# A change to a kernel

A Trainium2 kernel in raw Bass. Each change is traced through the code before it is run; then its result is given, and at the end why.

## The inputs

From the reference program:

~~~python
D_MODEL = 1024
BATCH = 1
SEQ = 512
DEPTH = 1
HEAD_DIM = 64
MOBA_HEADS = 8
MOBA_BLOCK = 256
MOBA_TOPK = 3
SWA_Q_HEADS = 8
SWA_KV_HEADS = 2
SWA_WINDOW = 128
N_REL_BUCKETS = 32
REL_MAX_DISTANCE = 2048
D_FF = 4 * D_MODEL
Q_CHUNK = 128
NORM_EPS = 1e-6
MOBA_WIDTH = MOBA_HEADS * HEAD_DIM
SWA_Q_WIDTH = SWA_Q_HEADS * HEAD_DIM
SWA_KV_WIDTH = SWA_KV_HEADS * HEAD_DIM
N_ATTN_HEADS = MOBA_HEADS + SWA_Q_HEADS
IN_WIDTH = 3 * MOBA_WIDTH + SWA_Q_WIDTH + 2 * SWA_KV_WIDTH + 2 * D_MODEL
kernel_name = "hybrid_moba_swa_gated_block"
_drawn_inputs = setup_inputs
def setup_inputs(seed: int = 0) -> dict:
    key = jax.random.key(seed)
    ks = jax.random.split(key, 20)
    f32 = jnp.float32
    nrm = lambda k, shape, s: jax.random.normal(k, shape, f32) * s
    return {
        "x": nrm(ks[0], (BATCH, SEQ, D_MODEL), 1.0),
        "rel_bias": nrm(ks[1], (N_REL_BUCKETS, N_ATTN_HEADS), 0.5),
        "g_mix": 1.0 + nrm(ks[2], (DEPTH, D_MODEL), 0.02),
        "w_in": nrm(ks[3], (DEPTH, D_MODEL, IN_WIDTH), D_MODEL ** -0.5),
        "b_gate": nrm(ks[4], (DEPTH, 2 * D_MODEL), 0.02),
        "q_norm_a": 1.0 + nrm(ks[5], (DEPTH, HEAD_DIM), 0.02),
        "k_norm_a": 1.0 + nrm(ks[6], (DEPTH, HEAD_DIM), 0.02),
        "q_norm_b": 1.0 + nrm(ks[7], (DEPTH, HEAD_DIM), 0.02),
        "k_norm_b": 1.0 + nrm(ks[8], (DEPTH, HEAD_DIM), 0.02),
        "sinks": nrm(ks[9], (DEPTH, SWA_Q_HEADS), 0.5),
        "w_branch_a": nrm(ks[10], (DEPTH, MOBA_WIDTH, D_MODEL), MOBA_WIDTH ** -0.5),
        "w_branch_b": nrm(ks[11], (DEPTH, SWA_Q_WIDTH, D_MODEL), SWA_Q_WIDTH ** -0.5),
        "w_out": nrm(ks[12], (DEPTH, D_MODEL, D_MODEL), D_MODEL ** -0.5),
        "g_ffn": 1.0 + nrm(ks[13], (DEPTH, D_MODEL), 0.02),
        "w_ff1": nrm(ks[14], (DEPTH, D_MODEL, D_FF), D_MODEL ** -0.5),
        "w_ff2": nrm(ks[15], (DEPTH, D_FF, D_MODEL), D_FF ** -0.5),
    }
def setup_inputs(seed=0):
    import zlib
    import numpy as np
    out = dict(_drawn_inputs(seed))
    spreads = {}
    factors = {'g_mix': 8.0,
     'b_gate': 8.0,
     'q_norm_a': 8.0,
     'k_norm_a': 8.0,
     'q_norm_b': 8.0,
     'k_norm_b': 8.0,
     'sinks': 29.841,
     'g_ffn': 8.669}
    for name, (base, spread) in spreads.items():
        noise = np.random.default_rng([zlib.crc32(name.encode()), seed]).standard_normal(out[name].shape)
        drawn = base * np.exp(spread * noise) if base else spread * noise
        out[name] = __import__('jax').numpy.asarray(drawn.astype(out[name].dtype))
    for name, factor in factors.items():
        out[name] = (out[name] * factor).astype(out[name].dtype)
    return out
~~~

## The kernel

This version passes the check below. Parts that the changes do not touch are left out, as marked.

~~~python
import numpy as np
import concourse.bass as bass
from concourse import mybir
from contextlib import ExitStack
D, S, HD, DFF = 1024, 512, 64, 4096
P = 128
KT = D // P
QT = S // P
NBUCKET, MAXDIST, WINDOW = 32, 2048, 128
EPS = 1e-6
MASK = -1e30
NH = 16
N_QKV, N_GATE, N_BRANCH, N_OUT = 18, 16, 8, 8
G_GATE = N_QKV
G_BRANCH = G_GATE + N_GATE
G_OUT = G_BRANCH + N_BRANCH
G_FF = G_OUT + N_OUT
CHUNKS = 4
PER_CHUNK = 16
N_SLABS = G_FF + CHUNKS * PER_CHUNK
LATE = G_BRANCH + 2
LOOP_FROM = LATE + 2
RAW, WS = 4, 2
FIRST = 2
WARM_UP = 10
QKV_KIND = ["k", "q", "q", "v", "q", "v", "q", "v"] + ["k", "q"] * 4 + ["v"] * 2
QKV_TILE = [0, 1, 2, 0, 3, 1, 4, 2] + [5, 9, 6, 10, 7, 11, 8, 12] + [3, 4]
FIRST_A = 8
Y_B, Y_A = 1, 9
C_MIX, C_FFN, C_BGATE, C_NORM, C_SINK, N_PAR = 0, 8, 16, 32, 36, 44
T_A, T_B, N_TAB = 0, 640, 1024
STEPS = 4 * NH // 2
def norm_column(slab):
    return C_NORM + (0 if slab < FIRST_A else 2) + (QKV_KIND[slab] == "q")
def build(nc, x_t, slabs, params, table, onehot, tab_dram, out):
    F32, R = mybir.dt.float32, mybir.dt.float32r
    ALU, ACT = mybir.AluOpType, mybir.ActivationFunctionType
    ctx = ExitStack()
    with ctx:
        def sb(name, shape, dt):
            return ctx.enter_context(nc.sbuf_tensor(name, shape, dt))
        def sem(name):
            return ctx.enter_context(nc.semaphore(name))
        w_raw = sb("w_raw", [P, RAW, D], F32)
        w_hi, w_lo = sb("w_hi", [P, WS, D], R), sb("w_lo", [P, WS, D], R)
        x_hi, x_lo = sb("x_hi", [P, KT, S], R), sb("x_lo", [P, KT, S], R)
        qk_hi, qk_lo = sb("qk_hi", [P, 13, S], R), sb("qk_lo", [P, 13, S], R)
        v_parts = sb("v_parts", [P, 5, QT, 4, HD], R)
        store = sb("store", [P, 16, S], F32)
        pt_hi, pt_lo = sb("pt_hi", [P, QT, S], R), sb("pt_lo", [P, QT, S], R)
        y_both = sb("y_both", [P, S], F32)
        probs = sb("probs", [P, 4, S], F32)
        bias_m = sb("bias_m", [P, 4, S], F32)
        r_all = sb("r_all", [P, S], F32)
        ident = sb("ident", [P, P], F32)
# ... lines 56 to 58 left out
        softmax = sb("softmax", [P, 3, 8], F32)
        neg, den, rec = (softmax[:, j, :] for j in range(3))
        bank = [ctx.enter_context(nc.psum_tensor(f"bank{i}", [P, 512], F32)) for i in range(8)]
# ... lines 62 to 74 left out
        tmp_a, tmp_b = probs[:, 0, :], probs[:, 1, :]
        arrived = [sem(f"slab_arrived{i}") for i in range(RAW)]
# ... lines 77 to 81 left out
        out_stored = sem("out_stored")
        const_ready, ident_ready = sem("const_ready"), sem("ident_ready")
        par_ready = sem("par_ready")
        w_hi_ready, w_lo_ready = sem("w_hi_ready"), sem("w_lo_ready")
        slab_done = sem("slab_done")
        acc_read = sem("acc_read")
# ... lines 88 to 100 left out
        scores_done, max_ready = sem("scores_done"), sem("max_ready")
# ... lines 102 to 110 left out
        x1_hi_ready, x1_lo_ready = sem("x1_hi_ready"), sem("x1_lo_ready")
        x1sq_ready, x1sum_ready = sem("x1sq_ready"), sem("x1sum_ready")
        ms2_done, ms2_ready, r2_ready = sem("ms2_done"), sem("ms2_ready"), sem("r2_ready")
        relu_ready, u_hi_ready, u_lo_ready = sem("relu_ready"), sem("u_hi_ready"), sem("u_lo_ready")
        scaled_ready, rest_sum_ready = sem("scaled_ready"), sem("rest_sum_ready")
        out_ready = sem("out_ready")
        half_done = sem("half_done")
        def qk_count(slab):
            return sum(kind != "v" for kind in QKV_KIND[:slab])
        def v_count(slab):
            return sum(kind == "v" for kind in QKV_KIND[:slab])
        def read(g):
            return g - N_QKV + 1
        def acc(g):
            return bank[(0, 1, 2, 6, 7)[g % 5]]
        def is_v(g):
            return QKV_KIND[g] == "v"
        N_QK, N_V = qk_count(N_QKV), v_count(N_QKV)
        def key_tiles(i, qt):
            return QT - 1 - qt, min(2, qt + 1) if i < 8 else qt + 1
        HEADS = [slice(0, HD), slice(HD, P)]
# ... lines 132 to 156 left out
        def y_part(i):
            return store[0:HD, 14 + i % 2, :] if i < NH - 4 else bias_m[0:HD, i % 2, :]
        HALF_TOKENS = [slice(0, S // 2), slice(S // 2, S)]
        def load_first(engine, g):
            engine.dma_start(w_raw[:, g, 0:FIRST * P], slabs[g][:, 0:FIRST * P]).then_inc(first_arrived[g], 16)
        def load_rest(engine, g):
            engine.dma_start(w_raw[:, g, FIRST * P:D], slabs[g][:, FIRST * P:D]).then_inc(arrived[g], 16)
        block = ctx.enter_context(nc.Block())
        @block.sync
        def _(sp):
# ... lines 167 to 189 left out
            for g in range(2, G_FF):
# ... lines 191 to 203 left out
                load_slab(g)
            with sp.Fori(0, CHUNKS) as c:
                for k in range(PER_CHUNK):
                    g = sp.snap(c * PER_CHUNK + (G_FF + k))
                    sp.wait_ge(w_lo_ready, c * PER_CHUNK + (G_FF + k - RAW))
                    sp.dma_start(w_raw[:, (G_FF + k) % RAW, :],
                                 slabs[bass.ds(g, 1)].rearrange("a p n -> (a p) n")
                                 ).then_inc(arrived[(G_FF + k) % RAW], 16)
            for n in range(KT - 1):
                sp.wait_ge(out_ready, n + 1)
                sp.dma_start(out[n], store[:, 8 + n, :]).then_inc(out_stored, 16)
            for h, part in enumerate(HALF_TOKENS):
                sp.wait_ge(out_ready, KT + h)
                sp.dma_start(out[KT - 1][:, part], store[:, 8 + KT - 1, part]).then_inc(out_stored, 16)
            sp.wait_ge(out_stored, 16 * (KT + 1))
        @block.gpsimd
        def _(pool):
# ... lines 221 to 224 left out
            def split_lo(g, count, lots=1):
                pool.wait_ge(w_hi_ready, count)
                pool.tensor_tensor(w_lo[:, g % WS, :], w_raw[:, g % RAW, :],
                                   w_hi[:, g % WS, :].bitcast(F32), ALU.subtract).then_inc(w_lo_ready, lots)
# ... lines 229 to 239 left out
            def y_lo(p):
                pool.wait_ge(y_hi_ready, p + 1)
                pool.tensor_tensor(qk_lo[:, y_tile(p), :], y_both[:, :], qk_hi[:, y_tile(p), :].bitcast(F32),
                                   ALU.subtract).then_inc(y_lo_ready, 1)
# ... lines 244 to 258 left out
            with pool.Fori(0, (N_SLABS - LOOP_FROM) // RAW) as c:
                for k in range(RAW):
                    split_lo(LOOP_FROM + k, c * RAW + (LOOP_FROM + k + 3))
        @block.scalar
        def _(act):
            def split_hi(g, c=None):
                at = 0 if c is None else c * PER_CHUNK
                act.wait_ge(arrived[g % RAW], 16 * (g // RAW + 1) + (0 if c is None else c * (16 * PER_CHUNK // RAW)))
                if g >= WS:
                    act.wait_ge(slab_done, at + (g - WS + 1))
                act.activation(w_hi[:, g % WS, :], w_raw[:, g % RAW, :], ACT.Copy).then_inc(w_hi_ready, 1)
            def hi_part(g, part, loaded):
                act.wait_ge(loaded, 16)
                act.activation(w_hi[:, g, part], w_raw[:, g, part], ACT.Copy).then_inc(w_hi_ready, 1)
# ... lines 273 to 399 left out
            for n in range(N_OUT):
# ... lines 401 to 404 left out
                if n >= 3:
                    act.wait_ge(x1sum_ready, n - 2)
                act.activation((tmp_a, tmp_b)[n % 2] if n else r_all[:, :], store[:, n, :],
                               ACT.Square).then_inc(x1sq_ready, 1)
            def up(j, c, last=False):
                g = G_FF + j
                at = c * PER_CHUNK
                act.wait_ge(slab_done, at + (g + 1))
                act.activation(tmp_a, bank[g % 2][:, :], ACT.Relu).then_inc(relu_ready, 1)
                if isinstance(c, int):
                    split_hi(g + 2 + c * PER_CHUNK)
                else:
                    split_hi(g + 2, c)
                act.wait_ge(acc_read, at + read(g))
                act.activation(x_hi[:, j, :], tmp_b, ACT.Copy).then_inc(u_hi_ready, 1)
            act.wait_ge(x1sum_ready, N_OUT - 1)
            with act.Fori(0, CHUNKS - 1) as c:
                for j in range(8):
                    up(j, c)
                for n in range(8):
                    split_hi(G_FF + 8 + n + 2, c)
            for j in range(8):
                up(j, CHUNKS - 1)
            for n in range(6):
                split_hi(N_SLABS - 8 + n + 2)
        @block.vector
        def _(dve):
# ... lines 432 to 581 left out
            def y_lo(p):
                dve.wait_ge(y_hi_ready, p + 1)
                dve.tensor_tensor(qk_lo[:, y_tile(p), :], y_both[:, :], qk_hi[:, y_tile(p), :].bitcast(F32),
                                  ALU.subtract).then_inc(y_lo_ready, 1)
# ... lines 586 to 623 left out
            for n in range(N_OUT):
# ... lines 625 to 629 left out
                dve.memset(store[:, 8 + n, :], 0.0)
# ... lines 631 to 635 left out
                if n:
                    dve.wait_ge(x1sq_ready, n + 1)
                    if n > 1:
                        dve.wait_ge(x1sum_ready, n - 1)
                    dve.tensor_tensor(r_all[:, :], r_all[:, :], (tmp_a, tmp_b)[n % 2],
                                      ALU.add).then_inc(x1sum_ready, 1)
            def up(j, c):
                g = G_FF + j
                dve.wait_ge(relu_ready, c * 8 + (j + 1))
                if j:
                    dve.wait_ge(u_lo_ready, c * 8 + j)
                dve.tensor_tensor(tmp_b, tmp_a, tmp_a, ALU.mult).then_inc(acc_read, 1)
                dve.wait_ge(u_hi_ready, c * 8 + (j + 1))
                dve.tensor_tensor(x_lo[:, j, :], tmp_b, x_hi[:, j, :].bitcast(F32),
                                  ALU.subtract).then_inc(u_lo_ready, 1)
            with dve.Fori(0, CHUNKS - 1) as c:
                for j in range(8):
                    up(j, c)
                for n in range(8):
                    g = G_FF + 8 + n
                    dve.wait_ge(slab_done, c * PER_CHUNK + (g + 1))
                    dve.tensor_tensor(store[:, 8 + n, :], bank[g % 2][:, :], store[:, 8 + n, :],
                                      ALU.add).then_inc(acc_read, 1)
            dve.wait_ge(ms2_done, 1)
            dve.tensor_scalar(r_all[:, :], bank[6][:, :], EPS, None, ALU.add).then_inc(ms2_ready, 1)
            dve.wait_ge(ms2_ready, 1)
            dve.reciprocal(r_all[:, :], r_all[:, :]).then_inc(r2_ready, 1)
            for j in range(8):
                up(j, CHUNKS - 1)
            for n in range(8):
                g = N_SLABS - 8 + n
                o = store[:, 8 + n, :]
                dve.wait_ge(r2_ready, 1)
                dve.tensor_tensor(o, o, r_all[:, :], ALU.mult).then_inc(scaled_ready, 1)
                dve.wait_ge(scaled_ready, n + 1)
                dve.tensor_tensor(o, o, store[:, n, :], ALU.add).then_inc(rest_sum_ready, 1)
                dve.wait_ge(rest_sum_ready, n + 1)
                for h, part in enumerate(HALF_TOKENS if n == 7 else [slice(0, S)]):
                    if n < 7 or h:
                        dve.wait_ge(slab_done, g + 1)
                    else:
                        dve.wait_ge(half_done, 1)
                    if n:
                        dve.wait_ge(out_ready, n)
                    dve.tensor_tensor(tmp_a[:, part], bank[2 if h else g % 2][:, part], r_all[:, part],
                                      ALU.mult).then_inc(acc_read, 1)
                    dve.wait_ge(acc_read, read(g) + h)
                    dve.tensor_tensor(o[:, part], tmp_a[:, part], o[:, part], ALU.add).then_inc(out_ready, 1)
        @block.tensor
        def _(pe):
            def products(out_, pairs, start, stop):
                last = None
                for a, (wh, wl, xh, xl) in enumerate(pairs):
                    first, end = start and a == 0, stop and a == len(pairs) - 1
                    pe.matmul(out_, wh, xh, start=first, stop=False)
                    pe.matmul(out_, wh, xl, start=False, stop=False)
                    last = pe.matmul(out_, wl, xh, start=False, stop=end)
                return last
            def weight(g, kt):
                c = slice(P * kt, P * kt + P)
                return w_hi[:, g % WS, c], w_lo[:, g % WS, c]
            def slab_part(g, acc, moving, kts, start=True, stop=True):
                return products(acc[:, :], [weight(g, kt) + moving(kt) for kt in kts], start, stop)
            def from_x(kt):
                return x_hi[:, kt, :], x_lo[:, kt, :]
# ... lines 701 to 737 left out
            def mean_square(total, out_):
                return pe.matmul(out_[:, :], ones[:, :].to_broadcast([P, P]), total, start=True, stop=True)
# ... lines 740 to 744 left out
            AFTER = {(3, 0): 0, (3, 2): 1, (3, 7): 2, (5, 3): 3}
# ... lines 746 to 891 left out
            def out_part(n, kts):
                g = G_OUT + n
                if kts[0] == 0:
                    pe.wait_ge(w_lo_ready, g)
                    if n >= 2:
                        pe.wait_ge(acc_read, read(g - 2))
                for kt in kts:
                    if n == 0:
                        pe.wait_ge(m_lo_ready, kt + 1)
                    last = slab_part(g, bank[5 + n % 2], from_x, [kt], kt == 0, kt == KT - 1)
                if kts[-1] == KT - 1:
                    last.then_inc(slab_done, 1)
            out_part(0, range(KT - 1))
# ... lines 905 to 907 left out
            for n in range(2, N_OUT):
                out_part(n, range(KT))
            def feed_forward(c, last_chunk=False):
                at = c * PER_CHUNK
                for j in range(8):
                    g = G_FF + j
                    pe.wait_ge(w_lo_ready, at + g)
                    pe.wait_ge(acc_read, at + read(g - 2))
                    for kt in range(KT):
                        if j == 0:
                            pe.wait_ge(x1_lo_ready, kt + 1)
                        last = slab_part(g, bank[g % 2], from_qk, [kt], kt == 0, kt == KT - 1)
                    last.then_inc(slab_done, 1)
                for n in range(8):
                    g = G_FF + 8 + n
                    pe.wait_ge(w_lo_ready, at + g)
                    pe.wait_ge(acc_read, at + read(g - 2))
                    if last_chunk and n == 7:
                        for part, b, done in zip(HALF_TOKENS, (g % 2, 2), (half_done, slab_done)):
                            last = products(bank[b][:, part], [weight(g, kt) + tuple(a[:, part] for a in from_x(kt))
                                                                   for kt in range(KT)], True, True)
                            last.then_inc(done, 1)
                        break
                    for kt in range(KT):
                        if n == 0:
                            pe.wait_ge(u_lo_ready, c * 8 + (kt + 1))
                        last = slab_part(g, bank[g % 2], from_x, [kt], kt == 0, kt == KT - 1)
                    last.then_inc(slab_done, 1)
            with pe.Fori(0, CHUNKS - 1) as c:
                feed_forward(c)
            pe.wait_ge(x1sum_ready, N_OUT - 1)
            mean_square(r_all[:, :], bank[6]).then_inc(ms2_done, 1)
            feed_forward(CHUNKS - 1, True)
# ... lines 941 to 949 left out
    for at, n, limit in ((T_A, T_B, S), (T_B, N_TAB - T_B, WINDOW)):
        d = np.arange(n) - (P - 1)
        row = np.where((d >= 0) & (d < limit), rel_bucket(d), NBUCKET)
        hot[row, at + np.arange(n)] = 1.0
    return hot
def as_slabs(w):
    n = w.shape[1] // P
    return w.reshape(KT, P, n, P).transpose(2, 1, 0, 3).reshape(n, P, D)
def kernel(**inputs):
# ... lines 959 to 964 left out
    at = np.cumsum([0, wa, wa, wa, wa, 2 * HD, 2 * HD, D])
# ... lines 966 to 974 left out
    ff1 = as_slabs(a["w_ff1"][0]).reshape(CHUNKS, 8, P, D)
    ff2 = np.stack([as_slabs(w) for w in a["w_ff2"][0].reshape(CHUNKS, D, D)])
    slabs = np.concatenate([as_slabs(w_qkv), as_slabs(w_branch), as_slabs(a["w_out"][0]),
                            np.concatenate([ff1, ff2], axis=1).reshape(CHUNKS * PER_CHUNK, P, D)])
    def columns(v):
        return v.reshape(-1, P).T
    def twice(v):
        return np.tile(v.reshape(-1, 1), (2, 1))
    params = np.concatenate(
        [columns(a["g_mix"]), columns(a["g_ffn"]), columns(a["b_gate"]), twice(a["k_norm_b"]),
         twice(a["q_norm_b"]), twice(a["k_norm_a"]), twice(a["q_norm_a"]),
         np.tile(a["sinks"].reshape(1, 8)[:, order_b], (P, 1))], axis=1)
# ... lines 987 to 994 left out
    aps = [nc.dram_tensor(k, v.shape, F32, kind="ExternalInput").ap() for k, v in arrays.items()]
    tab_dram = nc.dram_tensor("tab_dram", (NH, N_TAB), F32, kind="Internal").ap()
    out = nc.dram_tensor("out", (KT, P, S), F32, kind="ExternalOutput").ap()
    build(nc, *aps, tab_dram, out)
    r = run_bass_kernel_spmd(nc, [arrays], core_ids=[0])
    return r.results[0]["out"].reshape(D, S).T.reshape(1, S, D)
~~~

## The check

Each version is built for the chip and then run in the instruction-level simulator with its race detector on. The run must end, and the outputs must be finite and agree with the reference within bounds. A version can fail by a data race, a semaphore race, a deadlock, NaN or inf, wrong values, a read of memory that it has not written, or a refusal by the build. The simulator fills memory that was never written with NaN and refuses most reads of bytes that still belong to an earlier tile. The race detector takes semaphore waits and drains, with what follows from them, as order. Queue order serves between TensorE's matmuls and transposes, except in the row-tile case below; on another engine it does not order a compute instruction's write after an earlier compute instruction's read, whatever the distance. It also counts as data races, when nothing orders them, two engines on one PSUM bank and 32-partition quadrant, reads included; two matmuls from different row tiles of one tiling mode into one bank and quadrant; and two Pool instructions in which different Q7 cores both read or both write the same 16 partitions, the cores being counted from each operand's start partition. A wait on an engine's compute instruction covers its earlier compute instructions. Most reads of SBUF or PSUM bytes last written under another tensor's name are refused, padding included.

## Change 1, to the kernel above

~~~diff
--- before.py
+++ after.py
@@ -15,11 +15,12 @@
 G_BRANCH = G_GATE + N_GATE
 G_OUT = G_BRANCH + N_BRANCH
 G_FF = G_OUT + N_OUT
-CHUNKS = 4
-PER_CHUNK = 16
-N_SLABS = G_FF + CHUNKS * PER_CHUNK
+CHUNKS, TILES = 8, 4
+N_FF = CHUNKS * TILES
+G_DOWN = G_FF + N_FF
+N_SLABS = G_DOWN + N_FF
 LATE = G_BRANCH + 2
-LOOP_FROM = LATE + 2
+AHEAD = 7
 RAW, WS = 4, 2
 FIRST = 2
 WARM_UP = 10
@@ -29,6 +30,17 @@
 Y_B, Y_A = 1, 9
 C_MIX, C_FFN, C_BGATE, C_NORM, C_SINK, N_PAR = 0, 8, 16, 32, 36, 44
 T_A, T_B, N_TAB = 0, 640, 1024
+B11, B12, B21, B22 = range(4)
+PRODUCTS = 7
+X_BANK, Z_BANK, Y_BANK = 0, 2, 4
+BANK_OF = [X_BANK, Z_BANK, Y_BANK, X_BANK, Z_BANK, Y_BANK, Z_BANK]
+READ_LAST = [3, 6, 5, 0, 1, 2, 4]
+OPENS = (0, 1, 2)
+SUM_OF = [None, 1, 3, 0, 3, 1, 2]
+SLOT = [0, 1, 2, 3, 0, 1, 2]
+FREED_BY = [4, 5, 6, 3, 0, 1, 2]
+U_ORDER = [0, 4, 1, 2, 3, 5, 6]
+T_UNITS, B_UNITS = (1, 2, 4, 6), (0, 3, 5)
 STEPS = 4 * NH // 2
 def norm_column(slab):
     return C_NORM + (0 if slab < FIRST_A else 2) + (QKV_KIND[slab] == "q")
@@ -39,15 +51,22 @@
     with ctx:
         def sb(name, shape, dt):
             return ctx.enter_context(nc.sbuf_tensor(name, shape, dt))
+        def two(name, shape):
+            at = nc.sbuf_base
+            first = sb(name, shape, R)
+            return first, nc.alloc_sbuf_tensor_at(name + "_again", shape, F32, offset=at)
         def sem(name):
             return ctx.enter_context(nc.semaphore(name))
         w_raw = sb("w_raw", [P, RAW, D], F32)
         w_hi, w_lo = sb("w_hi", [P, WS, D], R), sb("w_lo", [P, WS, D], R)
-        x_hi, x_lo = sb("x_hi", [P, KT, S], R), sb("x_lo", [P, KT, S], R)
-        qk_hi, qk_lo = sb("qk_hi", [P, 13, S], R), sb("qk_lo", [P, 13, S], R)
+        x_hi, x_hi_again = two("x_hi", [P, KT, S])
+        x_lo, x_lo_again = two("x_lo", [P, KT, S])
+        qk_hi, qk_hi_again = two("qk_hi", [P, 13, S])
+        qk_lo, qk_lo_again = two("qk_lo", [P, 13, S])
         v_parts = sb("v_parts", [P, 5, QT, 4, HD], R)
         store = sb("store", [P, 16, S], F32)
-        pt_hi, pt_lo = sb("pt_hi", [P, QT, S], R), sb("pt_lo", [P, QT, S], R)
+        pt_hi = sb("pt_hi", [P, QT, S], R)
+        pt_lo, pt_lo_again = two("pt_lo", [P, QT, S])
         y_both = sb("y_both", [P, S], F32)
         probs = sb("probs", [P, 4, S], F32)
         bias_m = sb("bias_m", [P, 4, S], F32)
@@ -73,6 +92,28 @@
         hot = probs[0:NBUCKET + 1, 0:2, :].rearrange("p a n -> p (a n)")
         tabw = probs[0:NBUCKET + 1, 2, 0:NH]
         tmp_a, tmp_b = probs[:, 0, :], probs[:, 1, :]
+        def flat(block):
+            return block.rearrange("p a n -> p (a n)")
+        v_block = [v_parts[:, j, :, :, :].rearrange("p t a d -> p (t a d)") for j in range(5)]
+        raw_b = [flat(bias_m[:, 0:2, :]), flat(bias_m[:, 2:4, :]),
+                 flat(qk_hi_again[:, 8:10, :]), flat(qk_hi_again[:, 10:12, :])]
+        t_1, t_2 = flat(qk_lo_again[:, 8:10, :]), flat(qk_lo_again[:, 10:12, :])
+        unit_from = [raw_b[B11], t_2, t_1, raw_b[B21], raw_b[B12], raw_b[B22], t_2]
+        unit_hi = v_block[0:4]
+        unit_lo = [v_block[4], flat(pt_hi[:, 0:2, :]), flat(pt_hi[:, 2:4, :]), flat(pt_lo[:, 0:2, :])]
+        u_raw = probs
+        def u_block(row, part):
+            return u_raw[:, row:row + 3:2, S // 2 * part:S // 2 * (part + 1)]
+        def halves(tile):
+            return tile.rearrange("p (a n) -> p a n", a=2)
+        a11, a12, a21, a22 = u_block(0, 0), u_block(1, 0), u_block(0, 1), u_block(1, 1)
+        s_2, s_3 = halves(x_lo_again[:, 7, :]), halves(x_hi_again[:, 7, :])
+        s_4 = halves(y_both[:, :])
+        u_from = [a11, s_2, a21, a12, s_3, s_4, a22]
+        sums = [[store[:, 2 * j + m, :] for m in range(2)] for j in range(4)]
+        common = [pt_lo_again[:, 2 + m, :] for m in range(2)]
+        x1_rows = store[:, 8:16, :].rearrange("p (t a) n -> p t (a n)", a=2)
+        ms2, r2 = softmax[:, 0, 0:QT], softmax[:, 1, 0:QT]
         arrived = [sem(f"slab_arrived{i}") for i in range(RAW)]
         x_arrived = [sem(f"x_arrived{i}") for i in range(KT)]
         par_arrived = sem("par_arrived")
@@ -109,12 +150,16 @@
         m_hi_ready, m_lo_ready = sem("m_hi_ready"), sem("m_lo_ready")
         x2_arrived = [sem(f"x2_arrived{i}") for i in range(KT)]
         x1_hi_ready, x1_lo_ready = sem("x1_hi_ready"), sem("x1_lo_ready")
-        x1sq_ready, x1sum_ready = sem("x1sq_ready"), sem("x1sum_ready")
-        ms2_done, ms2_ready, r2_ready = sem("ms2_done"), sem("ms2_ready"), sem("r2_ready")
-        relu_ready, u_hi_ready, u_lo_ready = sem("relu_ready"), sem("u_hi_ready"), sem("u_lo_ready")
-        scaled_ready, rest_sum_ready = sem("scaled_ready"), sem("rest_sum_ready")
+        x1t_done, x1_rows_ready, zero_ready = sem("x1t_done"), sem("x1_rows_ready"), sem("zero_ready")
+        ms2_ready, r2_ready = sem("ms2_ready"), sem("r2_ready")
+        relu_ready, u_ready, s_ready = sem("relu_ready"), sem("u_ready"), sem("s_ready")
+        u_hi_ready, u_lo_ready = sem("u_hi_ready"), sem("u_lo_ready")
+        b_arrived = [sem(f"b_arrived{i}") for i in range(4)]
+        t_ready, t_lo_ready, b_lo_ready = sem("t_ready"), sem("t_lo_ready"), sem("b_lo_ready")
+        unit_hi_ready = sem("unit_hi_ready")
+        product_done, sum_read = sem("product_done"), sem("sum_read")
+        rest_sum_ready = sem("rest_sum_ready")
         out_ready = sem("out_ready")
-        half_done = sem("half_done")
         def qk_count(slab):
             return sum(kind != "v" for kind in QKV_KIND[:slab])
         def v_count(slab):
@@ -156,7 +201,20 @@
             return bank[2] if e else bank[7]
         def y_part(i):
             return store[0:HD, 14 + i % 2, :] if i < NH - 4 else bias_m[0:HD, i % 2, :]
-        HALF_TOKENS = [slice(0, S // 2), slice(S // 2, S)]
+        def unit_count(k, c):
+            return c * PRODUCTS + (k + 1)
+        def u_count(k, c):
+            return c * PRODUCTS + (U_ORDER.index(k) + 1)
+        def product_count(k, m, c):
+            return c * (2 * PRODUCTS) + (2 * PRODUCTS + 2 * k + m + 1)
+        def freed_count(k, c):
+            return product_count(FREED_BY[k], 1, c) - (2 * PRODUCTS if FREED_BY[k] >= k else 0)
+        def sum_at(k, m):
+            return common[m] if k == 0 else sums[SUM_OF[k]][m]
+        def tokens(j, m):
+            return m + 2 * (j // 2)
+        def x1_part(j, m):
+            return store[:, 8 + 2 * tokens(j, m) + j % 2, :]
         def load_first(engine, g):
             engine.dma_start(w_raw[:, g, 0:FIRST * P], slabs[g][:, 0:FIRST * P]).then_inc(first_arrived[g], 16)
         def load_rest(engine, g):
@@ -187,7 +245,14 @@
             load_rest(sp, 1)
             sp.dma_start(hot, onehot).then_inc(tab_arrived, 16)
             sp.dma_start(tabw[0:NBUCKET, :], table).then_inc(tab_arrived, 16)
-            for g in range(2, G_FF):
+            def load_down(b, src):
+                sp.dma_start(raw_b[b], src).then_inc(b_arrived[b], 16)
+            def slab_of(c, g):
+                if isinstance(c, int):
+                    return slabs[c * TILES + g]
+                at = sp.snap(c * TILES + g)
+                return slabs[bass.ds(at, 1)].rearrange("a p n -> (a p) n")
+            for g in range(2, G_FF + AHEAD):
                 if g == 16:
                     sp.wait_ge(tab_copied, 2)
                     sp.dma_start(tab_dram, tab).then_inc(tab_stored, 16)
@@ -201,21 +266,35 @@
                     n = g - G_BRANCH - 6
                     sp.wait_ge(acc_read, read(G_BRANCH + n))
                     sp.dma_start(store[:, n, :], x_t[n]).then_inc(x2_arrived[n], 16)
+                if G_OUT + 5 <= g < G_OUT + 9:
+                    if g == G_OUT + 5:
+                        sp.wait_ge(max_ready, 2 * STEPS)
+                        sp.wait_ge(slab_done, G_OUT)
+                    b = (B11, B12, B22, B21)[g - G_OUT - 5]
+                    load_down(b, slabs[G_DOWN + b])
                 load_slab(g)
-            with sp.Fori(0, CHUNKS) as c:
-                for k in range(PER_CHUNK):
-                    g = sp.snap(c * PER_CHUNK + (G_FF + k))
-                    sp.wait_ge(w_lo_ready, c * PER_CHUNK + (G_FF + k - RAW))
-                    sp.dma_start(w_raw[:, (G_FF + k) % RAW, :],
-                                 slabs[bass.ds(g, 1)].rearrange("a p n -> (a p) n")
-                                 ).then_inc(arrived[(G_FF + k) % RAW], 16)
-            for n in range(KT - 1):
+            def load_up(j, c):
+                src = slab_of(c, G_FF + j)
+                sp.wait_ge(w_lo_ready, c * TILES + (G_FF + j - RAW))
+                sp.dma_start(w_raw[:, (G_FF + j) % RAW, :], src).then_inc(arrived[(G_FF + j) % RAW], 16)
+            def reload(b, k, c):
+                src = slab_of(c, G_DOWN + TILES + b)
+                sp.wait_ge(product_done, product_count(k, 1, c))
+                load_down(b, src)
+            def loads(c, ups):
+                for j in ups:
+                    load_up(j, c)
+                reload(B11, 2, c)
+                reload(B12, 4, c)
+                reload(B22, 5, c)
+                reload(B21, 5, c)
+            with sp.Fori(0, CHUNKS - 2) as c:
+                loads(c, range(AHEAD, AHEAD + TILES))
+            loads(CHUNKS - 2, [AHEAD])
+            for n, (j, m) in enumerate((j, m) for j in (0, 3, 1, 2) for m in range(2)):
                 sp.wait_ge(out_ready, n + 1)
-                sp.dma_start(out[n], store[:, 8 + n, :]).then_inc(out_stored, 16)
-            for h, part in enumerate(HALF_TOKENS):
-                sp.wait_ge(out_ready, KT + h)
-                sp.dma_start(out[KT - 1][:, part], store[:, 8 + KT - 1, part]).then_inc(out_stored, 16)
-            sp.wait_ge(out_stored, 16 * (KT + 1))
+                sp.dma_start(out[tokens(j, m)][:, S * (j % 2):S * (j % 2 + 1)], sums[j][m]).then_inc(out_stored, 16)
+            sp.wait_ge(out_stored, 16 * 8)
         @block.gpsimd
         def _(pool):
             pool.memset(ident[:, :], 0.0).then_inc(ident_ready, 1)
@@ -256,16 +335,39 @@
                     y_lo(step // 4 - 2)
             split_lo(G_BRANCH + 1, G_BRANCH + 4)
             split_lo(LATE + 1, LATE + 4)
-            with pool.Fori(0, (N_SLABS - LOOP_FROM) // RAW) as c:
-                for k in range(RAW):
-                    split_lo(LOOP_FROM + k, c * RAW + (LOOP_FROM + k + 3))
+            for n in range(N_OUT):
+                split_lo(LATE + 2 + n, LATE + 5 + n)
+            def zero(n):
+                pool.wait_ge(x1t_done, n + 1)
+                pool.wait_ge(x1_lo_ready, n + 1)
+                pool.memset(store[:, n, :], 0.0).then_inc(zero_ready, 1)
+            for n in range(LATE + 2 + N_OUT, G_FF + 3):
+                split_lo(n, n + 3)
+                zero(n - LATE - 2 - N_OUT)
+            for n in range(G_FF + 3 - LATE - 2 - N_OUT, KT):
+                zero(n)
+            def up_lo(j, c):
+                split_lo(G_FF + j, c * TILES + (G_FF + j + 3))
+            def down_lo(k, c):
+                pool.wait_ge(unit_hi_ready, unit_count(k, c))
+                pool.tensor_tensor(unit_lo[SLOT[k]], unit_from[k], unit_hi[SLOT[k]].bitcast(F32),
+                                   ALU.subtract).then_inc(b_lo_ready, 1)
+            def chunk_lows(c, last=False):
+                down_lo(0, c)
+                up_lo(3, c)
+                down_lo(3, c)
+                for j in () if last else (4, 5, 6):
+                    up_lo(j, c)
+                down_lo(5, c)
+            with pool.Fori(0, CHUNKS - 1) as c:
+                chunk_lows(c)
+            chunk_lows(CHUNKS - 1, True)
         @block.scalar
         def _(act):
-            def split_hi(g, c=None):
-                at = 0 if c is None else c * PER_CHUNK
-                act.wait_ge(arrived[g % RAW], 16 * (g // RAW + 1) + (0 if c is None else c * (16 * PER_CHUNK // RAW)))
+            def split_hi(g, c=0):
+                act.wait_ge(arrived[g % RAW], 16 * (g // RAW + 1) + c * (16 * TILES // RAW))
                 if g >= WS:
-                    act.wait_ge(slab_done, at + (g - WS + 1))
+                    act.wait_ge(slab_done, c * TILES + (g - WS + 1))
                 act.activation(w_hi[:, g % WS, :], w_raw[:, g % RAW, :], ACT.Copy).then_inc(w_hi_ready, 1)
             def hi_part(g, part, loaded):
                 act.wait_ge(loaded, 16)
@@ -397,36 +499,78 @@
                     gate(n + 1)
                 act.wait_ge(m_ready, n + 1)
                 act.activation(x_hi[:, n, :], tmp_a, ACT.Copy).then_inc(m_hi_ready, 1)
+            def x1_rows_copy(n):
+                act.wait_ge(x1t_done, n + 1)
+                act.activation(x1_rows[:, :, P * n:P * n + P], bank[n % 5][:, :].rearrange("p (t n) -> p t n", t=QT),
+                               ACT.Copy).then_inc(x1_rows_ready, 1)
             for n in range(N_OUT):
                 act.wait_ge(acc_read, read(G_OUT + n))
                 act.activation(qk_hi[:, n, :], store[:, n, :], ACT.Copy,
                                scale=par[:, C_FFN + n:C_FFN + n + 1]).then_inc(x1_hi_ready, 1)
                 split_hi(G_OUT + n + 2)
-                if n >= 3:
-                    act.wait_ge(x1sum_ready, n - 2)
-                act.activation((tmp_a, tmp_b)[n % 2] if n else r_all[:, :], store[:, n, :],
-                               ACT.Square).then_inc(x1sq_ready, 1)
-            def up(j, c, last=False):
-                g = G_FF + j
-                at = c * PER_CHUNK
-                act.wait_ge(slab_done, at + (g + 1))
-                act.activation(tmp_a, bank[g % 2][:, :], ACT.Relu).then_inc(relu_ready, 1)
-                if isinstance(c, int):
-                    split_hi(g + 2 + c * PER_CHUNK)
+                if n:
+                    x1_rows_copy(n - 1)
+            def relu(j, c):
+                act.wait_ge(slab_done, c * TILES + (G_FF + j + 1))
+                act.activation(u_raw[:, j % TILES, :], bank[7 - j % 2][:, :], ACT.Relu).then_inc(relu_ready, 1)
+            def square(j, c):
+                act.wait_ge(relu_ready, c * TILES + (j + 1))
+                u = u_raw[:, j % TILES, :]
+                act.activation(u, u, ACT.Square).then_inc(u_ready, 1)
+            def down_hi(k, c):
+                if k in T_UNITS:
+                    act.wait_ge(t_ready, c * 4 + {1: 2, 2: 1, 4: 3, 6: 4}[k])
                 else:
-                    split_hi(g + 2, c)
-                act.wait_ge(acc_read, at + read(g))
-                act.activation(x_hi[:, j, :], tmp_b, ACT.Copy).then_inc(u_hi_ready, 1)
-            act.wait_ge(x1sum_ready, N_OUT - 1)
+                    act.wait_ge(b_arrived[{0: B11, 3: B21, 5: B22}[k]], c * 16 + 16)
+                act.wait_ge(product_done, freed_count(k, c))
+                act.activation(unit_hi[SLOT[k]], unit_from[k], ACT.Copy).then_inc(unit_hi_ready, 1)
+            def u_part_hi(k, c):
+                if k in (1, 2, 4, 5):
+                    act.wait_ge(s_ready, c * 4 + {4: 1, 2: 2, 1: 3, 5: 4}[k])
+                else:
+                    act.wait_ge(u_ready, c * TILES + (3 if k == 0 else 4))
+                act.activation(halves(x_hi[:, k, :]), u_from[k], ACT.Copy).then_inc(u_hi_ready, 1)
+            def chunk(c, last=False):
+                down_hi(0, c)
+                down_hi(1, c)
+                down_hi(2, c)
+                relu(1, c)
+                split_hi(G_FF + 3, c)
+                square(1, c)
+                down_hi(3, c)
+                relu(2, c)
+                if not last:
+                    split_hi(G_FF + 4, c)
+                square(2, c)
+                u_part_hi(0, c)
+                u_part_hi(4, c)
+                relu(3, c)
+                square(3, c)
+                for k in U_ORDER[2:]:
+                    u_part_hi(k, c)
+                if not last:
+                    split_hi(G_FF + 5, c)
+                    split_hi(G_FF + 6, c)
+                down_hi(4, c)
+                if not last:
+                    act.wait_ge(u_lo_ready, c * PRODUCTS + PRODUCTS)
+                    relu(4, c)
+                    square(4, c)
+                down_hi(5, c)
+                down_hi(6, c)
+            relu(0, 0)
+            split_hi(G_FF + 2)
+            square(0, 0)
+            x1_rows_copy(KT - 1)
+            act.wait_ge(x1_rows_ready, KT)
+            for t in range(QT):
+                if t:
+                    act.wait_ge(ms2_ready, t)
+                act.activation(flat(u_raw[:, 2:4, :]), x1_rows[:, t, :], ACT.Square,
+                               accum_out=ms2[:, t:t + 1]).then_inc(ms2_ready, 1)
             with act.Fori(0, CHUNKS - 1) as c:
-                for j in range(8):
-                    up(j, c)
-                for n in range(8):
-                    split_hi(G_FF + 8 + n + 2, c)
-            for j in range(8):
-                up(j, CHUNKS - 1)
-            for n in range(6):
-                split_hi(N_SLABS - 8 + n + 2)
+                chunk(c)
+            chunk(CHUNKS - 1, True)
         @block.vector
         def _(dve):
             dve.memset(ones[:, :], 1.0 / D).then_inc(const_ready, 1)
@@ -627,60 +771,114 @@
                 dve.wait_ge(x2_arrived[n], 16)
                 dve.tensor_tensor(store[:, n, :], bank[5 + n % 2][:, :], store[:, n, :],
                                   ALU.add).then_inc(acc_read, 1)
-                dve.memset(store[:, 8 + n, :], 0.0)
                 dve.wait_ge(x1_hi_ready, n + 1)
                 dve.scalar_tensor_tensor(out=qk_lo[:, n, :], in0=store[:, n, :],
                                          scalar=par[:, C_FFN + n:C_FFN + n + 1],
                                          in1=qk_hi[:, n, :].bitcast(F32), op0=ALU.mult,
                                          op1=ALU.subtract).then_inc(x1_lo_ready, 1)
-                if n:
-                    dve.wait_ge(x1sq_ready, n + 1)
-                    if n > 1:
-                        dve.wait_ge(x1sum_ready, n - 1)
-                    dve.tensor_tensor(r_all[:, :], r_all[:, :], (tmp_a, tmp_b)[n % 2],
-                                      ALU.add).then_inc(x1sum_ready, 1)
-            def up(j, c):
-                g = G_FF + j
-                dve.wait_ge(relu_ready, c * 8 + (j + 1))
-                if j:
-                    dve.wait_ge(u_lo_ready, c * 8 + j)
-                dve.tensor_tensor(tmp_b, tmp_a, tmp_a, ALU.mult).then_inc(acc_read, 1)
-                dve.wait_ge(u_hi_ready, c * 8 + (j + 1))
-                dve.tensor_tensor(x_lo[:, j, :], tmp_b, x_hi[:, j, :].bitcast(F32),
+            def weight_sums(c):
+                dve.wait_ge(b_arrived[B11], c * 16 + 16)
+                dve.wait_ge(b_arrived[B12], c * 16 + 16)
+                dve.tensor_tensor(t_1, raw_b[B12], raw_b[B11], ALU.subtract).then_inc(t_ready, 1)
+                dve.wait_ge(b_arrived[B22], c * 16 + 16)
+                dve.wait_ge(t_ready, c * 4 + 1)
+                dve.tensor_tensor(t_2, raw_b[B22], t_1, ALU.subtract).then_inc(t_ready, 1)
+                down_lo(1, c)
+                down_lo(2, c)
+                dve.tensor_tensor(raw_b[B12], raw_b[B22], raw_b[B12], ALU.subtract).then_inc(t_ready, 1)
+                dve.wait_ge(b_arrived[B21], c * 16 + 16)
+                dve.tensor_tensor(t_2, raw_b[B21], t_2, ALU.subtract).then_inc(t_ready, 1)
+            def down_lo(k, c):
+                dve.wait_ge(unit_hi_ready, unit_count(k, c))
+                dve.tensor_tensor(unit_lo[SLOT[k]], unit_from[k], unit_hi[SLOT[k]].bitcast(F32),
+                                  ALU.subtract).then_inc(t_lo_ready, 1)
+            def u_part_lo(k, c):
+                dve.wait_ge(u_hi_ready, u_count(k, c))
+                dve.tensor_tensor(halves(x_lo[:, k, :]), u_from[k], halves(x_hi[:, k, :]).bitcast(F32),
                                   ALU.subtract).then_inc(u_lo_ready, 1)
+            def u_sums(c):
+                dve.wait_ge(u_ready, c * TILES + 3)
+                dve.tensor_tensor(s_3, a11, a21, ALU.subtract).then_inc(s_ready, 1)
+                u_part_lo(0, c)
+                u_part_lo(4, c)
+                dve.wait_ge(u_ready, c * TILES + 4)
+                dve.tensor_tensor(a21, a21, a22, ALU.add).then_inc(s_ready, 1)
+                dve.wait_ge(s_ready, c * 4 + 2)
+                dve.tensor_tensor(s_2, a21, a11, ALU.subtract).then_inc(s_ready, 1)
+                dve.wait_ge(s_ready, c * 4 + 3)
+                dve.tensor_tensor(s_4, a12, s_2, ALU.subtract).then_inc(s_ready, 1)
+                for k in U_ORDER[2:]:
+                    u_part_lo(k, c)
+            def add_product(k, m, c):
+                dve.wait_ge(product_done, product_count(k, m, c))
+                if k == 4:
+                    dve.wait_ge(sum_read, product_count(2, m, c))
+                to = sum_at(k, m)
+                dve.tensor_tensor(to, bank[BANK_OF[k] + m][:, :], to, ALU.add).then_inc(sum_read, 1)
+            def add_products(c):
+                for k in range(PRODUCTS):
+                    for m in range(2):
+                        add_product(k, m, c)
+                        if (k, m) == (1, 0):
+                            down_lo(4, c)
+                        if (k, m) == (3, 0):
+                            down_lo(6, c)
+            dve.wait_ge(x1_rows_ready, KT)
+            dve.wait_ge(zero_ready, KT)
+            dve.memset(flat(pt_lo_again[:, 2:4, :]), 0.0).then_inc(sum_read, 2 * PRODUCTS)
+            dve.wait_ge(ms2_ready, QT)
+            dve.tensor_scalar(r2, ms2, 1.0 / D, EPS, ALU.mult, ALU.add).then_inc(r2_ready, 1)
+            dve.wait_ge(r2_ready, 1)
+            dve.reciprocal(r2, r2).then_inc(r2_ready, 1)
             with dve.Fori(0, CHUNKS - 1) as c:
-                for j in range(8):
-                    up(j, c)
-                for n in range(8):
-                    g = G_FF + 8 + n
-                    dve.wait_ge(slab_done, c * PER_CHUNK + (g + 1))
-                    dve.tensor_tensor(store[:, 8 + n, :], bank[g % 2][:, :], store[:, 8 + n, :],
-                                      ALU.add).then_inc(acc_read, 1)
-            dve.wait_ge(ms2_done, 1)
-            dve.tensor_scalar(r_all[:, :], bank[6][:, :], EPS, None, ALU.add).then_inc(ms2_ready, 1)
-            dve.wait_ge(ms2_ready, 1)
-            dve.reciprocal(r_all[:, :], r_all[:, :]).then_inc(r2_ready, 1)
-            for j in range(8):
-                up(j, CHUNKS - 1)
-            for n in range(8):
-                g = N_SLABS - 8 + n
-                o = store[:, 8 + n, :]
-                dve.wait_ge(r2_ready, 1)
-                dve.tensor_tensor(o, o, r_all[:, :], ALU.mult).then_inc(scaled_ready, 1)
-                dve.wait_ge(scaled_ready, n + 1)
-                dve.tensor_tensor(o, o, store[:, n, :], ALU.add).then_inc(rest_sum_ready, 1)
-                dve.wait_ge(rest_sum_ready, n + 1)
-                for h, part in enumerate(HALF_TOKENS if n == 7 else [slice(0, S)]):
-                    if n < 7 or h:
-                        dve.wait_ge(slab_done, g + 1)
-                    else:
-                        dve.wait_ge(half_done, 1)
-                    if n:
-                        dve.wait_ge(out_ready, n)
-                    dve.tensor_tensor(tmp_a[:, part], bank[2 if h else g % 2][:, part], r_all[:, part],
-                                      ALU.mult).then_inc(acc_read, 1)
-                    dve.wait_ge(acc_read, read(g) + h)
-                    dve.tensor_tensor(o[:, part], tmp_a[:, part], o[:, part], ALU.add).then_inc(out_ready, 1)
+                weight_sums(c)
+                u_sums(c)
+                add_products(c)
+            c = CHUNKS - 1
+            weight_sums(c)
+            dve.wait_ge(sum_read, product_count(0, -1, c))
+            dve.wait_ge(r2_ready, 2)
+            for j in range(4):
+                for m in range(2):
+                    t = tokens(j, m)
+                    dve.scalar_tensor_tensor(out=sums[j][m], in0=sums[j][m], scalar=r2[:, t:t + 1], in1=x1_part(j, m),
+                                             op0=ALU.mult, op1=ALU.add).then_inc(rest_sum_ready, 1)
+            u_sums(c)
+            def scaled_product(k, m, ready):
+                t = tokens(SUM_OF[k], m)
+                to = sum_at(k, m)
+                dve.wait_ge(product_done, product_count(k, m, c))
+                dve.scalar_tensor_tensor(out=to, in0=bank[BANK_OF[k] + m][:, :], scalar=r2[:, t:t + 1], in1=to,
+                                         op0=ALU.mult, op1=ALU.add).then_inc(ready, 1)
+            def scaled_common(j):
+                for m in range(2):
+                    t = tokens(j, m)
+                    dve.scalar_tensor_tensor(out=sums[j][m], in0=common[m], scalar=r2[:, t:t + 1], in1=sums[j][m],
+                                             op0=ALU.mult, op1=ALU.add).then_inc(rest_sum_ready, 1)
+            dve.wait_ge(rest_sum_ready, 8)
+            add_product(0, 0, c)
+            add_product(0, 1, c)
+            scaled_product(1, 0, sum_read)
+            down_lo(4, c)
+            scaled_product(1, 1, sum_read)
+            scaled_product(2, 0, sum_read)
+            scaled_product(2, 1, sum_read)
+            dve.wait_ge(sum_read, product_count(2, 1, c))
+            scaled_common(3)
+            scaled_product(3, 0, out_ready)
+            down_lo(6, c)
+            scaled_product(3, 1, out_ready)
+            scaled_common(1)
+            dve.wait_ge(rest_sum_ready, 10)
+            scaled_product(4, 0, out_ready)
+            scaled_product(4, 1, out_ready)
+            scaled_common(2)
+            dve.wait_ge(rest_sum_ready, 12)
+            scaled_product(5, 0, out_ready)
+            scaled_product(5, 1, out_ready)
+            dve.wait_ge(rest_sum_ready, 14)
+            scaled_product(6, 0, out_ready)
+            scaled_product(6, 1, out_ready)
         @block.tensor
         def _(pe):
             def products(out_, pairs, start, stop):
@@ -901,43 +1099,67 @@
                     last = slab_part(g, bank[5 + n % 2], from_x, [kt], kt == 0, kt == KT - 1)
                 if kts[-1] == KT - 1:
                     last.then_inc(slab_done, 1)
+            def x1_transpose(n):
+                pe.wait_ge(acc_read, read(G_OUT + n))
+                if n >= 5:
+                    pe.wait_ge(x1_rows_ready, n - 4)
+                for t in range(QT):
+                    last = pe.transpose(bank[n % 5][:, P * t:P * t + P], store[:, n, P * t:P * t + P], ident[:, :])
+                    if (n, t) == (N_OUT - 2, 0):
+                        last.then_inc(product_done, 2 * PRODUCTS)
+                last.then_inc(x1t_done, 1)
             out_part(0, range(KT - 1))
             out_part(1, [0, 1])
             out_part(0, [KT - 1])
             out_part(1, range(2, KT))
+            x1_transpose(0)
             for n in range(2, N_OUT):
                 out_part(n, range(KT))
-            def feed_forward(c, last_chunk=False):
-                at = c * PER_CHUNK
-                for j in range(8):
-                    g = G_FF + j
-                    pe.wait_ge(w_lo_ready, at + g)
-                    pe.wait_ge(acc_read, at + read(g - 2))
-                    for kt in range(KT):
-                        if j == 0:
-                            pe.wait_ge(x1_lo_ready, kt + 1)
-                        last = slab_part(g, bank[g % 2], from_qk, [kt], kt == 0, kt == KT - 1)
-                    last.then_inc(slab_done, 1)
-                for n in range(8):
-                    g = G_FF + 8 + n
-                    pe.wait_ge(w_lo_ready, at + g)
-                    pe.wait_ge(acc_read, at + read(g - 2))
-                    if last_chunk and n == 7:
-                        for part, b, done in zip(HALF_TOKENS, (g % 2, 2), (half_done, slab_done)):
-                            last = products(bank[b][:, part], [weight(g, kt) + tuple(a[:, part] for a in from_x(kt))
-                                                                   for kt in range(KT)], True, True)
-                            last.then_inc(done, 1)
-                        break
-                    for kt in range(KT):
-                        if n == 0:
-                            pe.wait_ge(u_lo_ready, c * 8 + (kt + 1))
-                        last = slab_part(g, bank[g % 2], from_x, [kt], kt == 0, kt == KT - 1)
-                    last.then_inc(slab_done, 1)
+                x1_transpose(n - 1)
+            def up(j, c):
+                g = G_FF + j
+                pe.wait_ge(w_lo_ready, c * TILES + g)
+                if j >= 2:
+                    pe.wait_ge(relu_ready, c * TILES + (j - 1))
+                slab_part(g, bank[7 - j % 2], from_qk, range(KT)).then_inc(slab_done, 1)
+            def product(k, c, last=False):
+                if k in T_UNITS:
+                    pe.wait_ge(t_lo_ready, c * 4 + (T_UNITS.index(k) + 1))
+                else:
+                    pe.wait_ge(b_lo_ready, c * 3 + (B_UNITS.index(k) + 1))
+                pe.wait_ge(u_lo_ready, u_count(k, c))
+                high, low = (halves(of[SLOT[k]]) for of in (unit_hi, unit_lo))
+                for m in range(2):
+                    back = READ_LAST[k]
+                    if last and k == 6:
+                        pe.wait_ge(out_ready, 3 + m)
+                    else:
+                        pe.wait_ge(sum_read, product_count(back, m, c) - (2 * PRODUCTS if back >= k else 0))
+                    out_ = bank[BANK_OF[k] + m][:, :]
+                    for p in range(2):
+                        at = slice(S // 2 * p + P * m, S // 2 * p + P * m + P)
+                        u_high, u_low = x_hi[:, k, at], x_lo[:, k, at]
+                        pe.matmul(out_, u_high, high[:, p, :], start=(k in OPENS and p == 0), stop=False,
+                                  skip_group_check=True)
+                        pe.matmul(out_, u_high, low[:, p, :], start=False, stop=False, skip_group_check=True)
+                        last = pe.matmul(out_, u_low, high[:, p, :], start=False, stop=(p == 1),
+                                         skip_group_check=True)
+                    last.then_inc(product_done, 1)
+            pe.wait_ge(w_lo_ready, G_FF)
+            for kt in range(KT):
+                pe.wait_ge(x1_lo_ready, kt + 1)
+                last = slab_part(G_FF, bank[7], from_qk, [kt], kt == 0, kt == KT - 1)
+            last.then_inc(slab_done, 1)
+            x1_transpose(N_OUT - 1)
             with pe.Fori(0, CHUNKS - 1) as c:
-                feed_forward(c)
-            pe.wait_ge(x1sum_ready, N_OUT - 1)
-            mean_square(r_all[:, :], bank[6]).then_inc(ms2_done, 1)
-            feed_forward(CHUNKS - 1, True)
+                for j in range(1, TILES + 1):
+                    up(j, c)
+                for k in range(PRODUCTS):
+                    product(k, c)
+            for j in range(1, TILES):
+                up(j, CHUNKS - 1)
+            for k in range(PRODUCTS):
+                product(k, CHUNKS - 1, True)
 def rel_bucket(n):
     n = np.maximum(n, 0)
     exact = NBUCKET // 2
@@ -972,10 +1194,10 @@
                             va[:, 2], va[:, 3], ga, gb], axis=1)
     branch_b = a["w_branch_b"][0].reshape(8, HD, D)[order_b].reshape(wa, D)
     w_branch = np.concatenate([branch_b, a["w_branch_a"][0]], axis=0)
-    ff1 = as_slabs(a["w_ff1"][0]).reshape(CHUNKS, 8, P, D)
-    ff2 = np.stack([as_slabs(w) for w in a["w_ff2"][0].reshape(CHUNKS, D, D)])
+    half = D // 2
+    down = a["w_ff2"][0].reshape(CHUNKS, 2, 2, P, 2, half).transpose(0, 2, 4, 3, 1, 5).reshape(N_FF, P, D)
     slabs = np.concatenate([as_slabs(w_qkv), as_slabs(w_branch), as_slabs(a["w_out"][0]),
-                            np.concatenate([ff1, ff2], axis=1).reshape(CHUNKS * PER_CHUNK, P, D)])
+                            as_slabs(a["w_ff1"][0]), down])
     def columns(v):
         return v.reshape(-1, P).T
     def twice(v):
@@ -994,7 +1216,7 @@
     F32 = mybir.dt.float32
     aps = [nc.dram_tensor(k, v.shape, F32, kind="ExternalInput").ap() for k, v in arrays.items()]
     tab_dram = nc.dram_tensor("tab_dram", (NH, N_TAB), F32, kind="Internal").ap()
-    out = nc.dram_tensor("out", (KT, P, S), F32, kind="ExternalOutput").ap()
+    out = nc.dram_tensor("out", (QT, P, D), F32, kind="ExternalOutput").ap()
     build(nc, *aps, tab_dram, out)
     r = run_bass_kernel_spmd(nc, [arrays], core_ids=[0])
-    return r.results[0]["out"].reshape(D, S).T.reshape(1, S, D)
+    return r.results[0]["out"].reshape(1, S, D)
~~~

### Trace

1. Hunks in diff order.
- Constants: 8 chunks of 4 up tiles; seven-product tables (`BANK_OF`, `SLOT`, `FREED_BY`, `READ_LAST`).
- `two(...)`: second F32 names over `x_hi`, `x_lo`, `qk_hi`, `qk_lo`, `pt_lo`.
- Views: `raw_b` (bias_m, qk_hi tiles 8-11), `t_1`/`t_2` (qk_lo tiles 8-11), units on v_parts/pt, `s_2..s_4`, sums in store 0-7, x1 rows in store 8-15.
- Semaphores: `b_arrived`, `t_ready`, `t_lo_ready`, `b_lo_ready`, `unit_hi_ready`, `product_done`, `sum_read` and others added; old ones removed.
- Count helpers.
- SP: block loads, reloads, new stores. Pool: zeroing and low parts. ACT: relu, square, high parts. DVE: sums. PE: x1 transposes, ups, products on banks 0-5, ups on 7 and 6.
- Host: `down` layout, `out` as (QT, P, D).

2. Layout. `reshape(CHUNKS, 2, 2, P, 2, half).transpose(0, 2, 4, 3, 1, 5)` puts d_ff tile 2a+b in block row b, half a. `u_raw[:, row:row+3:2, ...]` takes tiles row and row+2, the same pairing. Block index 2b+column gives B11, B12, B21, B22 as 0 to 3. The operands match.

3. Algebra. The units are B11, T2, T1, B21, T3, B22, B21-T2; the stationary sides are A11, S2, S1, A12, S3, S4, A22. Bank X reads P1 (to `common`), then P1+P2 (to sums 0). Bank Z reads S2T2 (to sums 1), then that plus S3T3 (to sums 3), then that minus P4 (to sums 2). Bank Y reads S1T1 (to sums 3), then that plus S4B22 (to sums 1). `common` is added to sums 1, 2, 3. These are the four Winograd outputs. Scaling by 1/(ms+eps) after a squared relu equals normalising first.

4. Does accumulation survive the reads in the middle? The Trainium skill's PSUM page says a matmul without the first flag adds where the bit is set, and that a synchronised read mid-group is allowed. Only k = 0, 1, 2 with p = 0 start, each on its own bank pair. Transposes in banks 0-4 come before, and `sum_read` gets its 14 only after `x1_rows_ready` reaches 8. Closed.

5. Counts. `product_count(k,m,c)` = 14c+14+2k+m+1, with 14 preset by PE in `x1_transpose(6)`. `freed_count(0,0)` = 24-14 = 10, met by the preset. `freed_count(4,0)` = `product_count(0,1,0)` = 16, met by product 0. For c=3, `freed_count(2,3)` is `product_count(6,1,3)`-14 = 70-14 = 56, the end of chunk 2. Up slabs: preloads reach 56, the loop gives 57+4c to 60+4c for c = 0..5 (last 80), then 81 = G_FF+31. All 32 arrive.

6. Can the first block loads destroy live data? At g=47 SP waits `max_ready` of 2*STEPS and `slab_done` of G_OUT, so all branch matmuls on the y tiles have finished. Reloads: B11 waits product 2, whose T1 and whose predecessor's b_lo cover DVE, ACT and Pool reads. B12 waits product 4, after `down_lo(4)`. B22 and B21 wait product 5, after the Pool's `down_lo(5)` and DVE's T4. Each `b_arrived` has one load in flight and its waits precede the next load. Closed.

7. Names. `t_1`, `t_2`, `s_2`, `s_3` are written and read under the `_again` name; `x_hi[:, 7]` and `x_lo[:, 7]` are not read later under the old one. `common` is first written by the memset through `pt_lo_again`. `unit_lo[3]` is pt_lo tiles 0-1 only, disjoint. No stale-name read appears.

8. Possible deadlock in a chunk. ACT `split_hi(G_FF+6)` needs `up(4)`, which needs relu 2 (count 3 with relu 0) and slab 54's low part from Pool; neither depends on later ACT work. `down_hi(4)` needs product 0, which needs `u_lo` of k=0 and Pool's first low part, both earlier. The first transpose waits follow the same order on PE and ACT. No cycle.

9. Same-engine overwrites on ACT. `square` waits its own relu. `relu(4, c)` overwrites tile 0 only after `u_lo_ready` reaches 7c+7, and that covers all of ACT's `u_part_hi` reads. The mean-square writes to tiles 2-3 are covered for `relu(2)` because DVE waits `ms2_ready` of 4 before producing the `t_ready` that `down_hi(1)` waits on. Closed.

10. Same-engine overwrites on DVE in `u_sums`. `a21 = a21 + a22` follows the read of a21 by `s_3`; between them `u_part_lo(4)` waits `u_hi_ready`, and ACT's part 4 waited `s_ready` 1, which is that very instruction. Ordered. For sums 3, k=4 waits `sum_read` of k=2; for sums 1, product 5 waits `sum_read` of k=2, later than k=1. Ordered.

11. Same-engine overwrites on DVE in `weight_sums`, c=0. The order is: t_1 (t_ready 1); wait `t_ready` 1; t_2 = B22 - t_1 (t_ready 2); `down_lo(1)`; `down_lo(2)`; T3 into raw_b[B12] (t_ready 3); wait `b_arrived[B21]` 16; `dve.tensor_tensor(t_2, raw_b[B21], t_2, ALU.subtract)`. The T3 overwrite of B12 is safe against t_1's read by the wait on `t_ready` 1. What about t_2? `unit_from[1]` is `t_2`, so `down_lo(1)` reads it on DVE, and the last line writes the same bytes.

12. Is that read ordered before that write? `down_lo(1)` increments `t_lo_ready`; the only waiter is PE in `product`. Waits on DVE after it are `unit_hi_ready` 3 and `b_arrived[B21]` 16. The first comes from ACT's `down_hi(2)`, which waits `t_ready` 1 and `product_done` 56-56+14 = 14 (for c=0, 28-14 = 14), the preset from before the chunk. The second comes from an SP load waiting on `slab_done`. Neither follows from `down_lo(1)`.

13. For a middle trip, c=3: `unit_hi_ready` 24 depends on product 6 of chunk 2, and `b_arrived[B21]` 64 on product 5 of chunk 2. Both precede this chunk's `down_lo(1)`. The final call with c=7 has the same shape. ACT's own read of t_2 is safe, since `down_lo(1)` waits `unit_hi_ready` of k=1; the open pair is DVE against DVE. The check states that queue order outside TensorE does not order a write after an earlier read, whatever the distance, so T3 and `down_lo(2)` in between do not help. The earlier code's `dve.wait_ge(u_lo_ready, c * 8 + j)` before rewriting `tmp_b` served exactly this purpose.

14. Remaining places. The later reuse of t_2 in the next chunk is covered, as DVE waits product 6, which needed `t_lo_ready` 4. Last-chunk sums wait `rest_sum_ready` 10, 12, 14 before each reuse. Product 6 of the last chunk waits `out_ready` 3+m, the k=4 reads of bank Z. Operands are legal: Pool touches only SBUF, and each DVE op takes at most one PSUM input. Left-out `load_slab` and `exps` are not needed for the finding.

15. Weighing. Arithmetic, counts, aliases and progress close. The unordered DVE read and rewrite of `t_2` is present on every schedule and met in the first chunk, before any output. The forecast is a data race on `t_2` between `down_lo(1)` and the T4 subtraction.

Verdict before the run: it fails with a data race (chance of passing: 13 in 100).

### Result

The version deadlocked.

~~~text
DeadlockException: Deadlock detected!
simulate(): machine quiescent with 19 timeline(s) still parked — deadlock:
  Core 0: DVE waits for PE, PE waits for DVE.
  The program has branches, so an instruction said to be still to come may never run.
  Core 0: DVE is stuck at I-2769 (TensorTensor, kernel.py:817): product_done (Sem201) is 27 and must be >= 28. PE I-5228 (Matmult, kernel.py:1145) adds 1 on each pass of its loop, and PE is stuck in that loop at I-5368; 27 more instructions would add to it.
  Core 0: PE is stuck at 
~~~

## Trying a fix

DVE's line wants `product_done` 28 and has 27. Since `product_count(6, 1, 0)` is 14+12+1+1, DVE stands at `add_product(6, 1)` of chunk 0, and only product 6's second half is missing. PE's own line is cut before its wait. In `product`, `last = pe.matmul(...)` rebinds the parameter `last`, so at m = 1 `if last and k == 6` holds even when False was passed. PE then waits `out_ready` 4, which DVE raises only after the loop. The `sum_read` wait belonging there needs 24, and DVE has already given 27. The change's reused name set this off. The repair must keep the flag apart from the matmul; renaming it does so for both calls. Step 12's unordered read and rewrite of `t_2` is a separate hazard, mended by a wait on `t_lo_ready`.

~~~diff
--- before.py
+++ after.py
@@ -788,4 +788,5 @@
                 dve.tensor_tensor(raw_b[B12], raw_b[B22], raw_b[B12], ALU.subtract).then_inc(t_ready, 1)
                 dve.wait_ge(b_arrived[B21], c * 16 + 16)
+                dve.wait_ge(t_lo_ready, c * 4 + 1)
                 dve.tensor_tensor(t_2, raw_b[B21], t_2, ALU.subtract).then_inc(t_ready, 1)
             def down_lo(k, c):
@@ -1123,5 +1124,5 @@
                     pe.wait_ge(relu_ready, c * TILES + (j - 1))
                 slab_part(g, bank[7 - j % 2], from_qk, range(KT)).then_inc(slab_done, 1)
-            def product(k, c, last=False):
+            def product(k, c, final=False):
                 if k in T_UNITS:
                     pe.wait_ge(t_lo_ready, c * 4 + (T_UNITS.index(k) + 1))
@@ -1132,5 +1133,5 @@
                 for m in range(2):
                     back = READ_LAST[k]
-                    if last and k == 6:
+                    if final and k == 6:
                         pe.wait_ge(out_ready, 3 + m)
                     else:
~~~

With the flag kept, product 6 in the loop waits `sum_read` 24 in chunk 0 and only the final call waits `out_ready`. The added wait counts four low parts per chunk, and `down_lo(1)` is the first, so it cannot block and orders the rewrite of `t_2`. Risk remains in later trips and the final chunk, which the first run never completed, and in the left-out lines; their printed counts close. Chance of passing: 82 in 100.

The patched version passed the check.

The pass confirms the renamed flag in all eight chunks, in the simulator; the patched version was not run on a chip. All three hunks ran together. An added wait cannot release a stuck engine, so the rename is what ended the deadlock. No run shows that the `t_lo_ready` wait was needed: the try's "separate hazard" was step 12's forecast from the check's rule, and no run reported a race on `t_2`. It is order beyond the deadlock's cure; T4 may no longer be issued before `down_lo(1)` completes. Nothing of the change is undone.

## Why change 1 failed

The deciding rule is Python's: assigning to a parameter's name replaces the argument, and a test of it while the program is being built takes any instruction object as true. The earlier `feed_forward(c, last_chunk=False)` kept its flag apart from its own `last`. A chip would hang too, since the emitted waits are circular; the Trainium skill's page on debugging hangs lists unsatisfiable semaphore waits as a cause.

The trace in hindsight. Step 14 stopped short: "Product 6 of the last chunk waits `out_ready` 3+m" is true of that chunk, but the step took the wait to be confined to it. Step 8's "No cycle" examined ACT, Pool and the ups, and left out PE's wait on `out_ready`. Step 15's claim that "progress" closes is false for the same reason.

The verdict of a data race was false: the run ended in a deadlock, after DVE had gone past the T4 subtraction in chunk 0, and reported no race on `t_2`. Steps 12 and 13 name no wait that orders the pair. The patched version adds one, so its pass does not test their claim, and it settles nothing about the chip.

Step 12's "56-56+14" is muddled: `freed_count(2, 0)` is 28 - 14 = 14, and the result stands.

To carry over. When a builder function takes a flag and its body also assigns that name, re-evaluate every test of the flag that can run after the assignment, on a later loop trip too; here the wait was chosen while the program was being built, by an instruction object.
